# A change to a kernel

A Trainium2 kernel in Tile. Each change is traced through the code before it is run; then its result is given, and at the end why.

## The inputs

From the reference program:

~~~python
D_MODEL = 1024
BATCH = 1
SEQ = 256
DEPTH = 1
CHUNK = 64
HEAD_DIM = 64
N_BRANCH = 4
BRANCH_WIDTH = D_MODEL // N_BRANCH
CONV_WIDTH = 3
SC_WIDTH = BRANCH_WIDTH
SB_HEADS = BRANCH_WIDTH // HEAD_DIM
SB_WIDTH = SB_HEADS * HEAD_DIM
SB_BLOCK = 128
RW_HEADS = BRANCH_WIDTH // HEAD_DIM
RW_WIDTH = RW_HEADS * HEAD_DIM
RW_DECAY_LORA = 64
RW_A_LORA = 64
RW_GATE_LORA = 128
RW_GN_EPS = 64e-5
RW_DECAY_SCALE = math.exp(-0.5)
SG_GROUPS = 4
SG_WIDTH = BRANCH_WIDTH
SG_GROUP_WIDTH = SG_WIDTH // SG_GROUPS
SG_CHUNK = 128
D_FF = ((8 * D_MODEL // 3 + 127) // 128) * 128
RMS_EPS = 1e-6
LN_EPS = 1e-5
SC_OFF = 0
SB_OFF = SC_OFF + 3 * SC_WIDTH
RW_OFF = SB_OFF + 3 * SB_WIDTH
RW_COLS = 3 * RW_WIDTH + RW_DECAY_LORA + RW_A_LORA + RW_GATE_LORA
SG_OFF = RW_OFF + RW_COLS
GATE_OFF = SG_OFF + 2 * SG_WIDTH
IN_COLS = GATE_OFF + N_BRANCH * D_MODEL
DEPTH_2 = 2
N_A = DEPTH_2 // 2
N_B = DEPTH_2 - N_A
MIX_WIDTH = D_MODEL
MEM_LEN = 256
MEM_HEADS = 4
SWA_KV_HEADS = 4
EPS = 1e-6
def setup_inputs(seed=0):
    out = dict(first_inputs(seed))
    for name, value in second_inputs(seed + 1).items():
        if name != "x":
            out[name + "_2"] = value
    return out
def setup_inputs(seed=0):
    import zlib
    import numpy as np
    out = dict(_drawn_inputs(seed))
    spreads = {}
    factors = {'gate_b': 3.319,
     'rw_w2': 3.731,
     'rw_a0': 6.818,
     'rw_k_k': 8.0,
     'rw_k_a': 6.116,
     'rw_gn_g': 6.726,
     'rw_gn_b': 8.0,
     'sg_ln_g': 8.0,
     'sg_ln_b': 29.939,
     'sg_b': 5.686,
     'norm_mix_2': 4.231,
     'pool_scale_2': 4.195,
     'kv_norm_2': 8.0,
     'k_norm_2': 21.74,
     'q_norm_2': 22.258,
     'mem_norm_2': 8.0,
     'mem_q_norm_2': 8.0,
     'mem_k_norm_2': 8.0,
     'sinks_2': 64.0,
     'norm_mlp_2': 5.162}
    for name, (base, spread) in spreads.items():
        noise = np.random.default_rng([zlib.crc32(name.encode()), seed]).standard_normal(out[name].shape)
        drawn = base * np.exp(spread * noise) if base else spread * noise
        out[name] = jnp.asarray(drawn.astype(out[name].dtype))
    for name, factor in factors.items():
        out[name] = (out[name] * factor).astype(out[name].dtype)
    return out
~~~

## The kernel

This version passes the check below. Parts that the changes do not touch are left out, as marked.

~~~python
import math
from contextlib import ExitStack
import numpy as np
import concourse.bass as bass
from concourse import mybir
F32 = mybir.dt.float32
F32R = mybir.dt.float32r
I32 = mybir.dt.int32
AF = mybir.ActivationFunctionType
ALU = mybir.AluOpType
AX = mybir.AxisListType
P = 128
T = 256
D = 1024
KT = D // P
NFF = 2816 // P
NFF2 = 4096 // P
CH = 64
RMS_EPS = 1e-6
LN_EPS = 1e-5
GN_EPS = 64e-5
DECAY = math.exp(-0.5)
BIG = 1e30
LEVELS = (2, 4, 8, 16, 32)
WINDOWS = (2, 4, 8, 16)
POOL_BLOCKS = ((0, 0), (1, 0), (0, 1), (1, 1), (2, 1), (1, 2), (2, 2))
SWA_PAIRS = ((0, 3), (1, 4), (2, 5), (6, 9), (7, 10), (8, 11))
SLOPES = [2.0 ** (-8.0 * (h + 1) / 12.0) for h in range(12)]
def _constants():
# ... lines 30 to 37 left out
    mix = [
# ... lines 39 to 42 left out
        ("chunk", np.tile((np.arange(T) % CH != 0) * 1.0, (P, 1))),
# ... lines 44 to 63 left out
    tt = np.arange(P)
# ... lines 65 to 70 left out
def _pack(parts, dtype):
    offs, cols, at = {}, [], 0
    for name, a in parts:
        a = np.ascontiguousarray(a, dtype=dtype)
        offs[name] = (at, at + a.shape[1])
        at += a.shape[1]
        cols.append(a)
    return offs, np.ascontiguousarray(np.concatenate(cols, axis=1))
COFF, CARR, CDT = {}, {}, {}
# ... lines 80 to 82 left out
PARAM_COLS = [
# ... lines 84 to 93 left out
NPV = _at
def build(tc, I, out):
# ... lines 96 to 98 left out
        def __init__(self, engine):
            self.engine = engine
        def __getattr__(self, name):
            f = getattr(self.engine, name)
            def call(*a, **k):
                ins = f(*a, **k)
                if stepping[0] and hasattr(ins, "ins"):
                    tc.keep_in_program_order(ins)
                return ins
            return call
    V, S, G, TE = nc.vector, nc.scalar, nc.gpsimd, Pinned(nc.tensor)
    ctx = ExitStack()
    def pool(name, psum=False):
        kw = {"space": bass.MemoryType.PSUM} if psum else {}
        return tc.tile_pool(name=name, bufs=1, **kw)
    uid = [0]
    hp = [30]
    def nm(base):
        uid[0] += 1
        return f"{base}_{uid[0]}"
# ... lines 119 to 123 left out
    def psum_mm():
        return ps.tile([P, 512], F32, name=nm("mm"), tag="mm", bufs=3)
    def psum(f):
        tag, n = {"M": ("sa", 3), "A": ("sa", 3), "B": ("sb", 2)}[f]
        return ps.tile([P, 512], F32, name=nm("ps"), tag=tag, bufs=n)
    def t8():
        return ap8.tile([P, KT, T], F32, name=nm("a8"), tag="a8", bufs=4)
    def tok8():
        return ap8.tile([P, 2, D], F32, name=nm("a8"), tag="a8", bufs=4)
    class Pair:
        def __init__(self, h, l):
            self.h, self.l = h, l
        def __getitem__(self, i):
            return Pair(self.h[i], self.l[i])
    def pair(make):
        return Pair(make(), make())
    def pair8(p=None, tag="a8", bufs=4):
        return pair(lambda: (p or ap8).tile([P, KT, T], F32R, name=nm(tag), tag=tag, bufs=bufs))
    def scr(shape, name, f="M", bufs=None):
        small = shape[-1] < 64
        tag = name if bufs else ("t" if small else "s") + f
        n = bufs or (16 if small else {"M": 6, "A": 6, "B": 4}[f])
        return sp.tile(shape, F32, name=nm(name), tag=tag, bufs=n)
    def load_split(src, kt, n=256, tag="w", bufs=4, size=1024):
        raw = wp.tile([P, size], F32, name=nm("raw"), tag=tag + "raw", bufs=bufs)
        wh = wp.tile([P, size], F32R, name=nm("wh"), tag=tag + "h", bufs=bufs)
        wl = wp.tile([P, size], F32R, name=nm("wl"), tag=tag + "l", bufs=bufs)
        m = kt * n
        nc.sync.dma_start(out=raw[:, :m].rearrange("p (k n) -> p k n", n=n), in_=src)
        with tc.high_priority(offset=hp[0]):
            S.copy(wh[:, :m], raw[:, :m])
            V.tensor_tensor(out=wl[:, :m], in0=raw[:, :m], in1=wh[:, :m].bitcast(F32), op=ALU.subtract)
        return Pair(*(z[:, :m].rearrange("p (k n) -> p k n", n=n) for z in (wh, wl)))
    def mm3(o, a, b, first, last):
        TE.matmul(o, a.h, b.h, start=first, stop=False)
        TE.matmul(o, a.h, b.l, start=False, stop=False)
        TE.matmul(o, a.l, b.h, start=False, stop=last)
    def late(ins):
        tc.keep_in_program_order(ins)
    def urgent():
        return tc.high_priority(offset=40)
    def ft(x, k):
        return x[k] if isinstance(x, list) else x[:, k]
    side = []
    def tick():
        stepping[0] = True
        for entry in list(side):
            entry[2] += entry[1]
            while entry[2] >= 1 and entry in side:
                entry[2] -= 1
                if next(entry[0], entry) is entry:
                    side.remove(entry)
        stepping[0] = False
    def beside(g, wait=0, rate=0.5):
        entry = [g, rate, 1 - rate * (1 + wait)]
        side.append(entry)
        return entry
    def finish(*entries):
        for entry in entries or list(side):
            if entry in side:
                side.remove(entry)
                for _ in entry[0]:
                    pass
    def both(gs, wait=0):
        for i, g in enumerate(gs):
            beside(g, wait + i)
    def fm_block(src, x, kt=KT, pre=None, bank=psum_mm, first_half=None):
        o = [bank()[:, :T] for _ in range(2)]
        n = 2 if pre else 4
        for a in range(0, kt, n):
            b = min(a + n, kt)
            w = pre[a // n] if pre else load_split(src[:, a:b], b - a)
            if a and first_half:
                finish(first_half)
            for j in range(2):
                c = slice(j * P, j * P + P)
                for k in range(a, b):
                    mm3(o[j], w[:, k - a, c], ft(x, k), k == 0, k == kt - 1)
                tick()
        return o
    def tm_block(src, x):
        o = [psum_mm()[:, :T] for _ in range(2)]
        for a in range(0, KT, 4):
            w = load_split(src[:, a : a + 4], 4)
            for j in range(2):
                c = slice(j * P, j * P + P)
                for k in range(a, a + 4):
                    mm3(o[j], ft(x, k)[:, c], w[:, k - a], k == 0, k == KT - 1)
                tick()
        return o
    def wide_block(src, x, kt):
        o = [psum_mm() for _ in range(2)]
        for a in range(0, kt, 2):
            w = load_split(src[:, a : a + 2], 2, 512)
            for j in range(2):
                c = slice(j * P, j * P + P)
                for k in range(a, a + 2):
                    mm3(o[j], ft(x, k)[:, c], w[:, k - a], k == 0, k == kt - 1)
                tick()
        return o
    def features(h, ks, use, f="M"):
        for k0 in ks[::2]:
            o = psum(f)
            for i in range(4):
                k, j = k0 + i // 2, i % 2
                TE.transpose(o[:, i * P : i * P + P], h[:, j, k * P : k * P + P], ident)
            for k in (k0, k0 + 1):
                use(k, o[:, (k - k0) * T : (k - k0) * T + T])
            yield
    def split(x, src):
        S.copy(x.h, src)
        V.tensor_tensor(out=x.l, in0=src, in1=x.h.bitcast(F32), op=ALU.subtract)
    def split_scaled(x, src, g):
        S.mul(x.h, src, g)
        V.scalar_tensor_tensor(out=x.l, in0=src, scalar=g, in1=x.h.bitcast(F32), op0=ALU.mult, op1=ALU.subtract)
    def stt(o, a, sc, b, op0=ALU.mult, op1=ALU.add):
        return V.scalar_tensor_tensor(out=o, in0=a, scalar=sc, in1=b, op0=op0, op1=op1)
    def tt(o, a, b, op=ALU.mult):
        return V.tensor_tensor(out=o, in0=a, in1=b, op=op)
    def ts(o, a, s1, s2=None, op0=ALU.mult, op1=None):
        if s2 is None:
            V.tensor_scalar(out=o, in0=a, scalar1=s1, scalar2=None, op0=op0)
        else:
            return V.tensor_scalar(out=o, in0=a, scalar1=s1, scalar2=s2, op0=op0, op1=op1)
    def squares(x, f="M", pin=False):
        acc = scr([P, T], "ssa", f)
        for k in range(KT):
            sq = acc if k == 0 else scr([P, T], "ssq", f)
            i = S.activation(out=sq, in_=ft(x, k), func=AF.Square)
            if k:
                tt(acc, acc, sq, ALU.add)
            elif pin:
                late(i)
        return acc
    def token_sums(o, acc):
        for j in range(2):
            TE.matmul(o[:, j : j + 1], acc[:, j * P : j * P + P], ones[:, 0:1], start=True, stop=True)
        return o
    def power(r, z=None):
        G.tensor_tensor(out=r, in0=r if z is None else z, in1=mhalf[:, : r.shape[-1]], op=ALU.pow)
    def mean_sq(sqs, f="M", dst=None):
        r = scr([P, 2], "msq", f) if dst is None else dst
        ts(r, token_sums(psum(f)[:, 0:2], sqs), 1.0 / D, RMS_EPS, ALU.mult, ALU.add)
        return r
    class TokenSums:
        def __init__(self, name):
            self.ss = cp.tile([P, 2, 2], F32, name=nm("ss" + name), tag="ss", bufs=3)
        def add(self, z, j, cb):
            sq = scr([P, 512], "sqw", bufs=1)
            S.activation(out=sq, in_=z, func=AF.Square, accum_out=self.ss[:, j, cb : cb + 1])
        def mean(self, dst=None):
            r = scr([P, 2], "msq") if dst is None else dst
            tt(r, self.ss[:, :, 0], self.ss[:, :, 1], ALU.add)
            ts(r, r, 1.0 / D, RMS_EPS, ALU.mult, ALU.add)
            return r
    def spread(r, f="M"):
        o = psum(f)[:, :T]
        for j in range(2):
            TE.matmul(o[:, j * P : j * P + P], r[:, j : j + 1].to_broadcast([P, P]), ident, start=True, stop=True)
        return o
    def spread_sb(r, dst=None, f="M"):
        s = scr([P, T], "rstd", bufs=1) if dst is None else dst
        S.copy(s, spread(r, f))
        return s
    def head_sums(sq, f, o=None, at=0):
        o = psum(f) if o is None else o
        for j in range(2):
            TE.matmul(o[:, at + 2 * j : at + 2 * j + 2], sq[:, j * P : j * P + P], bones[:, 0:P:64],
                      start=True, stop=True)
        return o
    def widen_heads(tmp, r):
        late(V.tensor_copy(tmp, r.rearrange("p (k o) -> p k o", o=1).to_broadcast([P, r.shape[-1], 64])))
    def spread_heads(tmp, n, f):
        o = psum(f)[:, : n * P]
        for j in range(2):
            for k in range(n // 2):
                i = j * n + 2 * k
                TE.matmul(o[:, k * T + j * P : k * T + j * P + P], flat(tmp[:, i : i + 2]), ident,
                          start=True, stop=True)
        return o
    def together(*parts):
        parts = list(parts)
        while parts:
            parts = [g for g in parts if next(g, parts) is not parts]
            yield
    def load_const(p, key):
        t = p.tile([P, CARR[key].shape[1]], CDT[key], name=nm(key), tag=key)
        nc.sync.dma_start(out=t, in_=I[key])
        return lambda name: t[:, COFF[key][name][0] : COFF[key][name][1]]
    def flat(z):
        return z.rearrange("p a b -> p (a b)")
    def over(z, n):
        return z.rearrange("p (o k) -> p o k", o=1).to_broadcast([P, n, z.shape[-1]])
    pv = cp.tile([P, NPV], F32, name="pv")
    nc.sync.dma_start(out=pv, in_=I["pv"])
    FIRST = ((0, 1), (1, 2), (2, 4), (4, 6), (6, 8))
    xT = t8()
    for a, b in FIRST:
        nc.scalar.dma_start(out=xT[:, a:b], in_=I["xT"][:, a:b])
    def pvec(name, a=0, b=None):
        lo, hi = PV[name]
        return pv[:, lo + a : hi if b is None else lo + b]
    S.preload_act_table(AF.Sigmoid)
    mhalf = cp.tile([P, 8], F32, name="mhalf")
    G.memset(mhalf, -0.5)
    cold = scr([P, T], "cold")
    V.memset(cold, 0.0)
    o = psum_mm()[:, :T]
    for _ in range(7):
        TE.matmul(o, cold[:, :P], cold, start=True, stop=True)
    ph1 = ExitStack()
    m1 = ph1.enter_context(pool("m1"))
    def mt(shape, name, dt=F32, tag=None, bufs=1):
        return m1.tile(shape, dt, name=nm(name), tag=tag or name, bufs=bufs)
    def q2(name, f, dt=F32, shape=(P, 2, T)):
        return m1.tile(list(shape), dt, name=nm(name), tag="q" + f, bufs={"A": 16, "B": 10}[f])
    xp = pair8()
    z_first = {b: psum("M") for b in (3, 1)}
    for a, b in FIRST:
        for k in range(a, b):
            split_scaled(xp[:, k], xT[:, k], pvec("mix_norm_g", k, k + 1))
        for z, o in z_first.items():
            w = load_split(I["w_in"][6 + z][:, a:b], b - a)
            for j in range(2):
                for k in range(a, b):
                    mm3(o[:, j * T : j * T + T], w[:, k - a, j * P : j * P + P], xp[:, k], k + j == 0, k + j == KT)
    CB = load_const(cp, "cb")
    ident, bones, ones = CB("ident"), CB("bones"), CB("ones")
    rtok, rs = cp.tile([P, 2], F32, name="rtok"), scr([P, T], "rstd", bufs=1)
    def input_norm():
        sqs = squares(xT, pin=True)
        yield
        yield
        yield
        power(rtok, mean_sq(sqs, "B"))
        yield
        spread_sb(rtok, rs, "B")
    beside(input_norm(), 0, 1.0)
    omu = mt([P, 8], "omu")
    ts(omu, pvec("rw_mu"), -1.0, 1.0, ALU.mult, ALU.add)
    oka = mt([P, 2], "oka")
    ts(oka, pvec("rw_k_a"), -1.0, 1.0, ALU.mult, ALU.add)
    zq = [None] * 4
    def shifted(b, o):
        zq[b] = q2("zl", "A")
        for j in range(2):
            n = 2 * b + j
            z = scr([P, T], "zr")
            with urgent():
                tt(z, o[j], rs)
            S.mul(zq[b][:, j], z, omu[:, n : n + 1])
            stt(zq[b][:, j, 1:], z[:, : T - 1], pvec("rw_mu", n, n + 1), zq[b][:, j, 1:])
    for b in (0, 2):
        o = fm_block(I["w_in"][6 + b], xp)
        if b == 0:
            finish()
            for z in (3, 1):
                shifted(z, [z_first[z][:, j * T : j * T + T] for j in range(2)])
            wlo = q2("wlo", "A")
            nc.sync.dma_start(out=wlo, in_=I["lora"])
            CM = load_const(m1, "cm")
            CI = load_const(m1, "ci")
        shifted(b, o)
    r2, k2_, v2, xx = zq
    yh = {}
    def y_pair(name, f):
        yh[name] = pair(lambda: q2("y" + name, f, F32R))
        return yh[name]
    def rwkv():
        sig, av, gv = q2("sig", "A"), q2("av", "A"), q2("gv", "A")
        sgx = scr([P, T], "sgx", "A")
        S.activation(out=sgx, in_=xx[:, 1], func=AF.Sigmoid)
        th = scr([P, T], "th", "A")
        S.activation(out=th[0:64], in_=xx[0:64, 0], func=AF.Tanh)
        yield
        ow, oa, og_ = psum("A"), psum("A"), psum("A")
        for j in range(2):
            c = slice(j * P, j * P + P)
            jt = slice(j * T, j * T + T)
            TE.matmul(ow[:, jt], wlo[0:64, 0, c], th[0:64], start=True, stop=True)
            TE.matmul(oa[:, jt], wlo[64:128, 0, c], xx[64:128, 0], start=True, stop=True)
            TE.matmul(og_[:, jt], wlo[:, 1, c], sgx, start=True, stop=True)
        for j in range(2):
            jt = slice(j * T, j * T + T)
            S.activation(out=sig[:, j], in_=ow[:, jt], func=AF.Sigmoid, bias=pvec("rw_w0", j, j + 1))
            S.activation(out=av[:, j], in_=oa[:, jt], func=AF.Sigmoid, bias=pvec("rw_a0", j, j + 1))
        S.copy(flat(gv), og_)
        yield
        sraw, scum = q2("sraw", "A", shape=(P, 8, CH)), q2("scum", "A", shape=(P, 8, CH))
        for j in range(2):
            V.tensor_tensor_scan(out=flat(sraw[:, 4 * j : 4 * j + 4]), data0=CM("chunk"), data1=sig[:, j],
# ... lines 415 to 420 left out
        kkr, sq = q2("kkr", "A"), q2("sq", "A")
        for j in range(2):
            S.mul(kkr[:, j], k2_[:, j], pvec("rw_k_k", j, j + 1))
        S.activation(out=sq, in_=kkr, func=AF.Square)
# ... lines 425 to 435 left out
        S.activation(out=ex, in_=ex, func=AF.Exp, scale=-DECAY)
        S.activation(out=flat(epos), in_=flat(scum), func=AF.Exp, scale=DECAY)
        S.activation(out=eneg, in_=scum, func=AF.Exp, scale=-DECAY)
        S.activation(out=gfac[:, 0:7], in_=gfac[:, 0:7], func=AF.Exp, scale=-DECAY)
# ... lines 440 to 464 left out
        for b in range(2):
# ... lines 466 to 476 left out
            X, Y, PX = (q2(n, "A", shape=(P, 4, P)) for n in ("X", "Y", "PX"))
# ... lines 478 to 494 left out
            def half(z, w):
                return z.rearrange("p (n w m) -> p n w m", w=2, m=m)[:, :, w]
            def half4(z, w):
                return z.rearrange("p h (n w m) -> p h n w m", w=2, m=m)[:, :, :, w]
            def packed(o):
                return o[:, :256].rearrange("p (h n m) -> p h n m", h=4, m=m)
            def lmask(name):
                return CI(name).rearrange("p (o n m) -> p o n m", o=1, m=m).to_broadcast([P, 4, nb, m])
            def level(b, lhs, rhs, w):
                o = psum("A")
                for h in range(4):
                    TE.matmul(o[:, 64 * h : 64 * h + 64], lhs[:, h], half(rhs[:, h], w), start=True, stop=True)
                return packed(o)
# ... lines 508 to 585 left out
        gnb, sq = q2("gnb", "A"), q2("sq", "A")
# ... lines 587 to 593 left out
        S.activation(out=sq, in_=yt, func=AF.Square)
# ... lines 595 to 623 left out
    def gated_output(name, br, first=False):
        b = yh[name]
        for cb in range(2):
# ... lines 627 to 643 left out
            tick()
    def scaled_keys(dst, z, gain, f):
        sq = scr([P, T], "ssq", f)
        S.activation(out=sq, in_=z, func=AF.Square)
        S.mul(dst, z, gain)
        return sq
    def head_factor(r, sums, m, f):
        two = lambda y: y.rearrange("p (o a) -> p o a", o=2)
        stt(two(r), m.rearrange("p (a o) -> p a o", o=1).to_broadcast([P, 2, 2]), 64.0 * RMS_EPS, two(sums))
        power(r)
    def normed_keys(dst, sq, f, m):
        yield
        r = scr([P, 4], "rk4", f)
        head_factor(r, head_sums(sq, f)[:, 0:4], m, f)
        yield
        wide = scr([P, 4, 64], "rkx", f)
        widen_heads(wide, r)
        yield
        tt(dst, dst, spread_heads(wide, 2, f))
    mem_gain = cp.tile([P, 2], F32, name="mem_gain")
    stt(mem_gain, pvec("mem_k_norm_2"), 8.0, pvec("mem_q_norm_2"), ALU.mult, ALU.mult)
    swa_gain = cp.tile([P, 1], F32, name="swa_gain")
    stt(swa_gain, pvec("k_norm_2"), 8.0, pvec("q_norm_2"), ALU.mult, ALU.mult)
    mkv = [(cp.tile([P, 2, T], F32, name=f"mk{l}"), cp.tile([P, 2, 256], F32, name=f"mv{l}")) for l in range(2)]
    mmem, rmem = cp.tile([P, 2], F32, name="mmem"), cp.tile([P, 2], F32, name="rmem")
    hm = []
    memT = t8()
    def memory_norm():
        nc.sync.dma_start(out=memT, in_=I["memT"])
        for _ in range(6):
            yield
        sqs = squares(memT, "B")
        for _ in range(6):
            yield
        power(rmem, mean_sq(sqs, "B", mmem))
        yield
    def memory(l):
        if l == 0:
            t = [mt([P, 4, T], "mem", F32R, "at", 4) for _ in range(4)]
            hm.append([Pair(*(t[2 * i + k // 4][:, k % 4] for i in range(2))) for k in range(KT)])
        else:
            t = [q2("mem", "A", F32R) for _ in range(8)]
            hm.append([Pair(*(t[4 * i + k // 2][:, k % 2] for i in range(2))) for k in range(KT)])
        for k in range(KT):
            split_scaled(hm[l][k], memT[:, k], pvec("mem_norm_2", 8 * l + k, 8 * l + k + 1))
            yield
    def memory_keys(l):
        o = fm_block(I["w_mkv"][l, 0], hm[l])
        return [scaled_keys(mkv[l][0][:, j], o[j], mem_gain[:, l : l + 1], "B") for j in range(2)]
    def memory_keys_norm(l, sqs):
        return together(*(normed_keys(mkv[l][0][:, j], sqs[j], "B", mmem) for j in range(2)))
    def memory_values(l):
        o = tm_block(I["w_mkv"][l, 1], hm[l])
        for j in range(2):
            S.mul(mkv[l][1][:, j], o[j], rmem[:, j : j + 1])
    rw = beside(rwkv(), 0, 0.6)
    bsb, csb, cx, ac = (q2(n, "B") for n in ("bsb", "csb", "cx", "ac"))
    for dst, blk in ((bsb, 0), (csb, 1), (cx, 2)):
        o = fm_block(I["w_in"][blk], xp)
        with urgent():
            for j in range(2):
                tt(dst[:, j], o[j], rs)
    tt(cx, cx, csb)
    for j in range(2):
        S.mul(ac[:, j], cx[:, j], pvec("sc_conv_w", 4 + j, 5 + j))
        stt(ac[:, j, 1:], cx[:, j, : T - 1], pvec("sc_conv_w", 2 + j, 3 + j), ac[:, j, 1:])
        stt(ac[:, j, 2:], cx[:, j, : T - 2], pvec("sc_conv_w", j, j + 1), ac[:, j, 2:])
    tt(ac, ac, bsb)
    split(y_pair("sc", "B"), ac)
    sgb = mt([P, 2, P], "sgb")
    nc.sync.dma_start(out=sgb, in_=I["sgb"])
    wm, lngb = q2("sgw", "B", shape=(P, 4, P)), q2("lngb", "B")
    nc.sync.dma_start(out=wm, in_=I["sgw"])
    nc.sync.dma_start(out=lngb, in_=I["lngb"])
    tt(wm, wm, over(CM("tril"), 4))
    ug, vg = q2("ug", "B"), q2("vg", "B")
    o = fm_block(I["w_in"][10], xp)
    with urgent():
        for j in range(2):
            tt(ug[:, j], o[j], rs)
    S.activation(out=ug, in_=ug, func=AF.Gelu_apprx_tanh)
    o = tm_block(I["w_in"][11], xp)
    for j in range(2):
        S.activation(out=vg[:, j], in_=o[j], func=AF.Gelu_apprx_tanh, scale=rtok[:, j : j + 1])
    def spatial():
        y = y_pair("sg", "B")
        mvs = []
        for n in range(2):
            bst = scr([P, 6], "bst", "B")
            V.bn_stats(out=bst, in_=vg[:, n])
            mv = scr([P, 2], "mv", "B")
            V.bn_aggr(out=mv, in_=bst)
            ts(mv[:, 1:2], mv[:, 1:2], LN_EPS, op0=ALU.add)
            power(mv[:, 1:2])
            mvs.append(mv)
        yield
        for n, mv in enumerate(mvs):
            late(ts(vg[:, n], vg[:, n], mv[:, 0:1], mv[:, 1:2], ALU.subtract, ALU.mult))
            tt(vg[:, n], vg[:, n], lngb[:, 0])
            tt(vg[:, n], vg[:, n], lngb[:, 1], ALU.add)
        for n in range(2):
            yield
            o = psum("B")
            for g in range(4):
                TE.matmul(o[64 * (g % 2) : 64 * (g % 2) + 64, (g // 2) * P : (g // 2) * P + P],
                          vg[:, n, 64 * g : 64 * g + 64], wm[:, g], start=True, stop=True)
            nt = slice(n * P, n * P + P)
            mx = scr([P, 2, P], "mx", "B")
            tt(mx, o[:, :T].rearrange("p (j t) -> p j t", j=2), sgb, ALU.add)
            tt(mx, mx, ug[:, :, nt])
            split(y[:, :, nt], mx)
    sg = beside(spatial(), 0, 1.0)
    zero = mt([P, 1], "zero")
    G.memset(zero, 0.0)
    qbd = [q2("qbd", "B") for _ in range(2)]
    for z in qbd:
        G.memset(z, 0.0)
    o = fm_block(I["w_in"][3], xp)
    with urgent():
        for j in range(2):
            tt(qbd[j][0:64, 0], o[j][0:64], rs[0:64])
            tt(qbd[j][64:128, 1], o[j][64:128], rs[64:128])
    finish(sg)
    kT_ = q2("kT", "B")
    o = fm_block(I["w_in"][4], xp)
    with urgent():
        for j in range(2):
            tt(kT_[:, j], o[j], rs)
    vtm = q2("vtm", "B")
    o = tm_block(I["w_in"][5], xp)
    with urgent():
        for j in range(2):
            S.mul(vtm[:, j], o[j], rtok[:, j : j + 1])
    def sb_weights(o, nh, nk):
        beta, keep, incl = (q2(n, "B", shape=(P, 512)) for n in ("beta", "keep", "incl"))
        S.activation(out=beta, in_=o, func=AF.Sigmoid, scale=0.125)
        S.activation(out=keep, in_=o, func=AF.Sigmoid, scale=-0.125)
        b3, k3 = (z.rearrange("p (h k) -> p h k", h=nh)[:, :, nk - P :] for z in (beta, keep))
        tt(b3, b3, over(CM("sbm"), nh))
        tt(k3, k3, over(CM("sbi"), nh), ALU.max)
        for h in range(nh):
            hk = slice(h * nk, h * nk + nk)
            V.tensor_tensor_scan(out=incl[:, hk][:, ::-1], data0=keep[:, hk][:, ::-1], data1=zero.to_broadcast([P, nk]),
                                 initial=1.0, op0=ALU.mult, op1=ALU.add)
        tt(beta[:, :511], beta[:, :511], incl[:, 1:])
        return beta
    def sb_transposed(w):
        o = psum("B")
        for i in range(4):
            TE.transpose(o[:, i * P : i * P + P], w[:, i * P : i * P + P], ident)
        wT = q2("wT", "B", shape=(P, 512))
        S.copy(wT, o)
        return wT
    def stick_breaking():
        o = psum("B")
        for j in range(2):
            for h in range(2):
                TE.matmul(o[:, (2 * j + h) * P : (2 * j + h + 1) * P], qbd[j][:, h, :P], kT_[:, j, :P],
                          start=True, stop=True)
        w = sb_weights(o, 4, P)
# ... lines 804 to 838 left out
    def memories():
        yield from memory(0)
        yield from memory(1)
# ... lines 842 to 859 left out
    memory_values(0)
    r = sums.mean()
    power(r)
    ksq = memory_keys(1)
    finish()
    xn = tok8()
    for j in range(2):
        late(S.mul(xn[:, j], x2[:, j], r[:, j : j + 1]))
    xp = pair8()
    def normalised_features():
        yield from features(xn, range(KT), lambda k, z: split_scaled(xp[:, k], z, pvec("ffn_norm_g", k, k + 1)))
    nf = beside(normalised_features(), 0, 1.0)
    memory_values(1)
    finish(nf)
    beside(memory_keys_norm(1, ksq))
    ph1.close()
    phb = ExitStack()
    bp = phb.enter_context(pool("bp"))
    bands = bp.tile([P, 4, 2 * T], F32R, name="bands")
    ph2 = ExitStack()
    fp = ph2.enter_context(pool("fp"))
    ff = pair(lambda: fp.tile([P, NFF, T], F32R, name=nm("ff")))
    def conv3(o, n):
        a = scr([P, T], "cv", "A")
        tap = lambda i: pvec("ffn_conv_w", 44 * i + n, 44 * i + n + 1)
        S.mul(a, o, tap(2))
        stt(a[:, 1:], o[:, : T - 1], tap(1), a[:, 1:])
        stt(a[:, 2:], o[:, : T - 2], tap(0), a[:, 2:])
        return a
    for n in range(NFF):
        o = fm_block(I["w_up"][n], xp)
        ga, va = conv3(o[0], n), conv3(o[1], NFF + n)
        S.activation(out=ga, in_=ga, func=AF.Silu)
        tt(va, va, ga)
        split(ff[:, n], va)
        if n in (4, 8):
            i = n // 4 - 1
            raw = bp.tile([P, 4, 256], F32, name=nm("raw"), tag="raw")
            nc.sync.dma_start(out=raw, in_=I["bands"][:, i])
            for a in range(2):
                S.copy(bands[:, 2 * i + a], flat(raw[:, 2 * a : 2 * a + 2]))
    gf = pvec("final_norm_g")
    gm = cp.tile([P, KT], F32, name="gm")
    tt(gm, gf, pvec("norm_mix_2", 0, 8))
    gp = pair8()
    x3, y3 = tok8(), x2
    gfb = fp.tile([P, D], F32, name="gfb")
    nc.sync.dma_start(out=gfb, in_=I["gfb"])
    sums3, sumsy = TokenSums("x3"), TokenSums("y3")
    gm_split = lambda k, z: split_scaled(gp[:, k], z, gm[:, k : k + 1])
    for cb in range(2):
        o = wide_block(I["w_dn"][cb], ff, NFF)
        c = slice(512 * cb, 512 * cb + 512)
        for j in range(2):
            with urgent():
                tt(x3[:, j, c], o[j], x2[:, j, c], ALU.add)
        tf = beside(features(x3, range(4 * cb, 4 * cb + 4), gm_split), 1, 1.0)
        for j in range(2):
            sums3.add(x3[:, j, c], j, cb)
# ... lines 919 to 921 left out
    def final_norms():
        r1, r2, m2 = (cp.tile([P, 2], F32, name=n) for n in ("r1", "r2", "m2"))
        sums3.mean(r1)
        ts(r2, r1, RMS_EPS)
        tt(m2, sumsy.ss[:, :, 0], sumsy.ss[:, :, 1], ALU.add)
        stt(m2, m2, 1.0 / D, r2)
        power(r1)
        power(r2, m2)
        return r1, r2, m2
    def q_heads(p, z, f, bufs=2):
        qb = p.tile([P, T], F32, name=nm("qb"), tag="qb" + f, bufs=bufs)
        sq = p.tile([P, T], F32, name=nm("qsq"), tag="qsq" + f, bufs=bufs)
        S.activation(out=sq, in_=z, func=AF.Square)
        S.copy(qb, z)
        return qb, sq
    def attend(p, f, dst, q, m, kT, vt, vh, swa=None):
        qb, sq = q
# ... lines 939 to 946 left out
        sc = p.tile([P, 2, 2 * T], F32, name=nm("sc"), tag="sc" + f)
# ... lines 948 to 987 left out
        for a in range(2):
            o = psum(f)
            pieces = [(s, tb) for s in range(2) for tb in range(2) if (s + 1) * P <= nks[tb]]
            for i, (s, tb) in enumerate(pieces):
                TE.transpose(o[:, i * P : i * P + P], sc[:, a, tb * T + s * P : tb * T + s * P + P], ident)
            n = len(pieces) * P
            pT = p.tile([P, 512], F32, name=nm("pT"), tag="pT" + f, bufs=2)
# ... lines 995 to 1001 left out
        for s in range(2):
            n = T if s == 0 or swa is None else P
            for a in range(2):
                TE.matmul(o[hs[a], T - n :], vt[:, s, vh[a] * 64 : vh[a] * 64 + 64], pTs[a][:, s * T : s * T + n],
                          start=(s == 0), stop=(s == 1))
        split(dst, o)
    def mem_attention(p, l, qs, m, y):
        return [attend(p, "AB"[j], y[:, 6 + j], qs[j], m, mkv[l][0][:, j], mkv[l][1], (2 * j, 2 * j + 1)) for j in range(2)]
    def mlp(h, hp_, sums, l, use, tf):
        ph = ExitStack()
        p = ph.enter_context(pool(nm("mlp")))
        u = pair(lambda: p.tile([P, NFF2, T], F32R, name=nm("u")))
        rs2 = p.tile([P, 2], F32, name=nm("rs2"), tag="rs2")
        V.reciprocal(rs2, sums.mean())
        for nb in range(NFF2 // 2):
            o = fm_block(I["w_up2"][l, nb], hp_, first_half=None if nb else tf)
            for j in range(2):
                n = 2 * nb + j
                r = scr([P, T], "rl", "A")
                S.activation(out=r, in_=o[j], func=AF.Relu)
                sq = scr([P, T], "rq", "A")
                tt(sq, r, r)
                split(u[:, n], sq)
        hn = tok8()
        tf = None
        for cb in range(2):
            o = wide_block(I["w_dn2"][l, cb], u, NFF2)
            c = slice(512 * cb, 512 * cb + 512)
            for j in range(2):
                with urgent():
                    stt(hn[:, j, c], o[j], rs2[:, j : j + 1], h[:, j, c])
            tf = use(hn, cb)
        ph.close()
        return hn, tf
    def out_half(l, a, y, h, hn, done=None):
        tf = None
        for cb in range(2):
            o = wide_block(I["w_out2"][l, cb, :, a : a + 4], [y[:, a + k] for k in range(4)], 4)
            c = slice(512 * cb, 512 * cb + 512)
            for j in range(2):
                with urgent():
                    tt(hn[:, j, c], o[j], h(j, c), ALU.add)
            if done:
                tf = done(hn, cb)
        return tf
    def to_mlp(l):
        sums, g = TokenSums("h"), pair8()
        use = lambda k, z: split_scaled(g[:, k], z, pvec("norm_mlp_2", 8 * l + k, 8 * l + k + 1))
        def done(hn, cb):
            tf = beside(features(hn, range(4 * cb, 4 * cb + 4), use), 1, 1.0)
            for j in range(2):
                sums.add(hn[:, j, 512 * cb : 512 * cb + 512], j, cb)
            return tf
        return g, sums, done
    hp[0] = 10
    ph3 = ExitStack()
    pp = ph3.enter_context(pool("pp"))
    CQ = load_const(pp, "cq")
    y = pair8(pp, "y", 2)
    uh, ul = (pp.tile([P, 2, 768], F32R, name=n) for n in ("uh", "ul"))
    dp = pair(lambda: pp.tile([P, 6, T], F32R, name=nm("dp")))
    o = fm_block(I["w_in2"][0, 3], gp, first_half=tf)
    qs = [q_heads(pp, o[j], "AB"[j], 1) for j in range(2)]
    W0 = WINDOWS[-1]
    mains = tm_block(I["w_in2"][0, 2], gp)
    r1, r2, m2 = final_norms()
    att = mem_attention(pp, 0, qs, m2, y)
    def pool_tile(n):
        ws = [WINDOWS[(n * P + 64 * a) // 192] for a in range(2)]
        inv = pp.tile([P, T], F32, name=nm("inv"), tag="inv", bufs=2)
        G.tensor_copy(inv[:, W0:], CQ("invw")[:, n : n + 1].to_broadcast([P, T - W0]))
        G.tensor_copy(inv[:, :W0], CQ("invc")[:, n * W0 : n * W0 + W0])
        o = psum_mm()
        parts = [(ws[0], slice(0, P))] if ws[0] == ws[1] else [(ws[a], slice(64 * a, 64 * a + 64)) for a in range(2)]
        for i, (w, ch) in enumerate(parts):
            for tb in range(2):
                band = bands[:, WINDOWS.index(w), tb * T : tb * T + T]
                for z in (uh, ul):
                    TE.matmul(o[:, i * T : i * T + T], z[:, tb, n * P : n * P + P], band,
                              start=(tb == 0 and z is uh), stop=(tb == 1 and z is ul))
        dd = scr([P, T], "dd")
        for i, (w, ch) in enumerate(parts):
            z = o[ch, i * T : i * T + T]
            tt(dd[ch], z, inv[ch])
        split(dp[:, n], dd)
    def main_block(nb, o=None):
        o = o or tm_block(I["w_in2"][0, nb], gp)
        for tb in range(2):
            cs, rc = slice(256 * nb, 256 * nb + 256), r2[:, tb : tb + 1]
            S.mul(uh[:, tb, cs], o[tb], rc)
            stt(ul[:, tb, cs], o[tb], rc, uh[:, tb, cs].bitcast(F32), ALU.mult, ALU.subtract)
    def pool_product(g):
        w = load_split(I["pool"][g], 8, P)
        for n in range(3):
            ks = [i for i, (k, m) in enumerate(POOL_BLOCKS) if m == n]
            o = psum_mm()[:, :T]
            for i in ks:
                k = 3 * g + POOL_BLOCKS[i][0]
                mm3(o, w[:, i], dp[:, k], i == ks[0], i == ks[-1])
            m = 3 * g + n
            split_scaled(y[:, m], o, pvec("pool_scale_2", m, m + 1))
    def residual(j, c):
        S.mul(y3[:, j, c], y3[:, j, c], r1[:, j : j + 1])
        return y3[:, j, c]
    main_block(2, mains)
    both(att, 1)
    def tiles(ns):
        yield
        for n in ns:
            pool_tile(n)
            if n % 2 == 0:
                yield
    beside(tiles((5, 4, 3, 2)))
    main_block(1)
    main_block(0)
    pool_product(1)
    tick()
    pool_tile(1)
    pool_tile(0)
    finish()
    h1 = tok8()
    out_half(0, 4, y, residual, h1)
    pool_product(0)
    g, sums, done = to_mlp(0)
    tf = out_half(0, 0, y, lambda j, c: h1[:, j, c], h1, done)
    ph3.close()
    phb.close()
    kvp = []
    sums2 = TokenSums("h2")
    kv_split = lambda k, z: split_scaled(kvp[0][:, k], z, pvec("kv_norm_2", k, k + 1))
    def after_mlp(hn, cb):
        kvp.extend([] if kvp else [pair8()])
        tf = beside(features(hn, range(4 * cb, 4 * cb + 4), kv_split), 1, 1.0)
        for j in range(2):
            sums2.add(hn[:, j, 512 * cb : 512 * cb + 512], j, cb)
        return tf
    h2, tf = mlp(h1, g, sums, 0, after_mlp, tf)
    ph4 = ExitStack()
    wa = ph4.enter_context(pool("wa"))
    CS = load_const(wa, "cs")
    snk = wa.tile([P, 12], F32, name="snk")
    nc.gpsimd.dma_start(out=snk, in_=I["sinks"])
    bq = pair8(wa, "bq", 2)
    kn = wa.tile([P, 2, T], F32, name="kn")
    o = fm_block(I["w_kv"][0], kvp[0], first_half=tf)
    ksq = [scaled_keys(kn[:, j], o[j], swa_gain, "B") for j in range(2)]
    mtok, rtok = wa.tile([P, 2], F32, name="mtok"), wa.tile([P, 2], F32, name="rtok")
    def kv_norm():
        power(rtok, sums2.mean(mtok))
        yield
    beside(kv_norm(), 1)
    qf = beside(features(h2, range(KT), lambda k, z: split_scaled(bq[:, k], z, pvec("norm_mix_2", 8 + k, 9 + k)), "B"))
    o = tm_block(I["w_kv"][1], kvp[0])
    vt = wa.tile([P, 2, 256], F32, name="vt")
    for j in range(2):
        S.mul(vt[:, j], o[j], rtok[:, j : j + 1])
    beside(together(*(normed_keys(kn[:, j], ksq[j], "B", mtok) for j in range(2))))
    finish(qf)
    y = pair8(wa, "y", 2)
    def queries(nb):
        o = fm_block(I["w_in2"][1, nb], bq)
        return [q_heads(wa, o[j], "AB"[j]) for j in range(2)]
    def windowed(nb, qs):
        def one(j):
            n = 2 * nb + j
            heads = SWA_PAIRS[n]
            return attend(wa, "AB"[j], y[:, n], qs[j], mtok, kn[:, n // 3], vt,
                          (heads[0] // 3, heads[1] // 3),
                          {"bias": [CS(f"bias{h}") for h in heads], "sinks": snk[:, 2 * n : 2 * n + 2]})
        return [one(0), one(1)]
    qs = queries(0)
    for nb in range(3):
        both(windowed(nb, qs), 0)
        qs = queries(nb + 1)
    tick()
    tick()
    both(mem_attention(wa, 1, qs, mtok, y), 0)
    h3 = tok8()
    out_half(1, 0, y, lambda j, c: h2[:, j, c], h3)
    finish()
    g, sums, done = to_mlp(1)
    tf = out_half(1, 4, y, lambda j, c: h3[:, j, c], h3, done)
    ph4.close()
    def store(hn, cb):
        for j in range(2):
            c = slice(512 * cb, 512 * cb + 512)
            (nc.sync, nc.scalar)[j].dma_start(out=out[:, j, c], in_=hn[:, j, c])
    mlp(h3, g, sums, 1, store, tf)
    ctx.close()
def _host_arrays(i):
    i = {k: np.ascontiguousarray(v) for k, v in i.items()}
    def fm(a):
        return np.ascontiguousarray(a.T.reshape(-1, P, a.shape[0]).transpose(1, 0, 2))
    def blocks(w, c=256):
        k, n = w.shape
        return np.ascontiguousarray(w.reshape(k // P, P, n // c, c).transpose(2, 1, 0, 3))
    def cols(v):
        return v.reshape(-1, P).T
    def twice(v):
        return np.concatenate([v, v]).reshape(P, 1)
    def pairs(a, axis):
        n = a.shape[axis]
        head = lambda h: a[:, 64 * h : 64 * h + 64] if axis else a[64 * h : 64 * h + 64]
        parts = [head(h) for pr in SWA_PAIRS for h in pr]
        parts.append(a[:, 768:] if axis else a[768:])
        return np.concatenate(parts, axis=axis)
    A = {}
# ... lines 1209 to 1258 left out
def kernel(**inputs):
# ... lines 1260 to 1264 left out
    I = {
        name: nc.dram_tensor("in_" + name, a.shape, mybir.dt.from_np(a.dtype), kind="ExternalInput").ap()
        for name, a in arrays.items()
    }
    out = nc.dram_tensor("out_h", (P, 2, D), F32, kind="ExternalOutput").ap()
# ... lines 1270 to 1275 left out
~~~

## The check

Each version is built for the chip and then run in the instruction-level simulator with its race detector on. The run must end, and the outputs must be finite and agree with the reference within bounds. A version can fail by a data race, a semaphore race, a deadlock, NaN or inf, wrong values, a read of memory that it has not written, or a refusal by the build. The simulator fills memory that was never written with NaN and refuses most reads of bytes that still belong to an earlier tile. Tile gives a tile its slot at its first write; tiles of one tag take their slots in the order in which the code first writes them, while other ready work may be reordered; a deadlock over slots is found when the kernel is built.

## Change 1, to the kernel above

~~~diff
--- before.py
+++ after.py
@@ -187,29 +187,42 @@
     def both(gs, wait=0):
         for i, g in enumerate(gs):
             beside(g, wait + i)
-    def fm_block(src, x, kt=KT, pre=None, bank=psum_mm, first_half=None):
-        o = [bank()[:, :T] for _ in range(2)]
-        n = 2 if pre else 4
-        for a in range(0, kt, n):
-            b = min(a + n, kt)
-            w = pre[a // n] if pre else load_split(src[:, a:b], b - a)
-            if a and first_half:
+    def fm_part(o, w, x, a, b, kt=KT):
+        for j in range(2):
+            c = slice(j * P, j * P + P)
+            for k in range(a, b):
+                mm3(o[:, j * T : j * T + T], w[:, k - a, c], ft(x, k), k + j == 0, k + j == kt)
+            tick()
+    def tm_part(o, w, x, a, b):
+        for j in range(2):
+            c = slice(j * P, j * P + P)
+            for k in range(a, b):
+                mm3(o[:, j * T : j * T + T], ft(x, k)[:, c], w[:, k - a], k + j == 0, k + j == KT)
+            tick()
+    def fm_block(src, x):
+        o = psum_mm()
+        for a in (0, 4):
+            fm_part(o, load_split(src[:, a : a + 4], 4), x, a, a + 4)
+        return o
+    def fm_blocks(srcs, x, first_half):
+        os_ = [psum_mm() for _ in range(2)]
+        for a in (0, 4):
+            if a:
                 finish(first_half)
-            for j in range(2):
-                c = slice(j * P, j * P + P)
-                for k in range(a, b):
-                    mm3(o[j], w[:, k - a, c], ft(x, k), k == 0, k == kt - 1)
-                tick()
-        return o
+            for o, src in zip(os_, srcs):
+                fm_part(o, load_split(src[:, a : a + 4], 4), x, a, a + 4)
+                if a:
+                    yield o
+        for src in srcs[2:]:
+            yield fm_block(src, x)
+    def halves(o):
+        return [o[:, :T], o[:, T:]]
+    def pairs(o):
+        return o.rearrange("p (j t) -> p j t", j=2)
     def tm_block(src, x):
-        o = [psum_mm()[:, :T] for _ in range(2)]
-        for a in range(0, KT, 4):
-            w = load_split(src[:, a : a + 4], 4)
-            for j in range(2):
-                c = slice(j * P, j * P + P)
-                for k in range(a, a + 4):
-                    mm3(o[j], ft(x, k)[:, c], w[:, k - a], k == 0, k == KT - 1)
-                tick()
+        o = psum_mm()
+        for a in (0, 4):
+            tm_part(o, load_split(src[:, a : a + 4], 4), x, a, a + 4)
         return o
     def wide_block(src, x, kt):
         o = [psum_mm() for _ in range(2)]
@@ -343,10 +356,7 @@
         for k in range(a, b):
             split_scaled(xp[:, k], xT[:, k], pvec("mix_norm_g", k, k + 1))
         for z, o in z_first.items():
-            w = load_split(I["w_in"][6 + z][:, a:b], b - a)
-            for j in range(2):
-                for k in range(a, b):
-                    mm3(o[:, j * T : j * T + T], w[:, k - a, j * P : j * P + P], xp[:, k], k + j == 0, k + j == KT)
+            fm_part(o, load_split(I["w_in"][6 + z][:, a:b], b - a), xp, a, b)
     CB = load_const(cp, "cb")
     ident, bones, ones = CB("ident"), CB("bones"), CB("ones")
     rtok, rs = cp.tile([P, 2], F32, name="rtok"), scr([P, T], "rstd", bufs=1)
@@ -364,21 +374,23 @@
     oka = mt([P, 2], "oka")
     ts(oka, pvec("rw_k_a"), -1.0, 1.0, ALU.mult, ALU.add)
     zq = [None] * 4
+    def scaled(dst, o):
+        with urgent():
+            tt(dst, pairs(o), over(rs, 2))
     def shifted(b, o):
         zq[b] = q2("zl", "A")
+        z = q2("zr", "B")
+        scaled(z, o)
         for j in range(2):
             n = 2 * b + j
-            z = scr([P, T], "zr")
-            with urgent():
-                tt(z, o[j], rs)
-            S.mul(zq[b][:, j], z, omu[:, n : n + 1])
-            stt(zq[b][:, j, 1:], z[:, : T - 1], pvec("rw_mu", n, n + 1), zq[b][:, j, 1:])
+            S.mul(zq[b][:, j], z[:, j], omu[:, n : n + 1])
+            stt(zq[b][:, j, 1:], z[:, j, : T - 1], pvec("rw_mu", n, n + 1), zq[b][:, j, 1:])
     for b in (0, 2):
         o = fm_block(I["w_in"][6 + b], xp)
         if b == 0:
             finish()
             for z in (3, 1):
-                shifted(z, [z_first[z][:, j * T : j * T + T] for j in range(2)])
+                shifted(z, z_first[z])
             wlo = q2("wlo", "A")
             nc.sync.dma_start(out=wlo, in_=I["lora"])
             CM = load_const(m1, "cm")
@@ -688,21 +700,18 @@
             split_scaled(hm[l][k], memT[:, k], pvec("mem_norm_2", 8 * l + k, 8 * l + k + 1))
             yield
     def memory_keys(l):
-        o = fm_block(I["w_mkv"][l, 0], hm[l])
+        o = halves(fm_block(I["w_mkv"][l, 0], hm[l]))
         return [scaled_keys(mkv[l][0][:, j], o[j], mem_gain[:, l : l + 1], "B") for j in range(2)]
     def memory_keys_norm(l, sqs):
         return together(*(normed_keys(mkv[l][0][:, j], sqs[j], "B", mmem) for j in range(2)))
     def memory_values(l):
-        o = tm_block(I["w_mkv"][l, 1], hm[l])
+        o = halves(tm_block(I["w_mkv"][l, 1], hm[l]))
         for j in range(2):
             S.mul(mkv[l][1][:, j], o[j], rmem[:, j : j + 1])
     rw = beside(rwkv(), 0, 0.6)
     bsb, csb, cx, ac = (q2(n, "B") for n in ("bsb", "csb", "cx", "ac"))
     for dst, blk in ((bsb, 0), (csb, 1), (cx, 2)):
-        o = fm_block(I["w_in"][blk], xp)
-        with urgent():
-            for j in range(2):
-                tt(dst[:, j], o[j], rs)
+        scaled(dst, fm_block(I["w_in"][blk], xp))
     tt(cx, cx, csb)
     for j in range(2):
         S.mul(ac[:, j], cx[:, j], pvec("sc_conv_w", 4 + j, 5 + j))
@@ -717,12 +726,9 @@
     nc.sync.dma_start(out=lngb, in_=I["lngb"])
     tt(wm, wm, over(CM("tril"), 4))
     ug, vg = q2("ug", "B"), q2("vg", "B")
-    o = fm_block(I["w_in"][10], xp)
-    with urgent():
-        for j in range(2):
-            tt(ug[:, j], o[j], rs)
+    scaled(ug, fm_block(I["w_in"][10], xp))
     S.activation(out=ug, in_=ug, func=AF.Gelu_apprx_tanh)
-    o = tm_block(I["w_in"][11], xp)
+    o = halves(tm_block(I["w_in"][11], xp))
     for j in range(2):
         S.activation(out=vg[:, j], in_=o[j], func=AF.Gelu_apprx_tanh, scale=rtok[:, j : j + 1])
     def spatial():
@@ -758,19 +764,16 @@
     qbd = [q2("qbd", "B") for _ in range(2)]
     for z in qbd:
         G.memset(z, 0.0)
-    o = fm_block(I["w_in"][3], xp)
+    o = halves(fm_block(I["w_in"][3], xp))
     with urgent():
         for j in range(2):
             tt(qbd[j][0:64, 0], o[j][0:64], rs[0:64])
             tt(qbd[j][64:128, 1], o[j][64:128], rs[64:128])
     finish(sg)
     kT_ = q2("kT", "B")
-    o = fm_block(I["w_in"][4], xp)
-    with urgent():
-        for j in range(2):
-            tt(kT_[:, j], o[j], rs)
+    scaled(kT_, fm_block(I["w_in"][4], xp))
     vtm = q2("vtm", "B")
-    o = tm_block(I["w_in"][5], xp)
+    o = halves(tm_block(I["w_in"][5], xp))
     with urgent():
         for j in range(2):
             S.mul(vtm[:, j], o[j], rtok[:, j : j + 1])
@@ -887,7 +890,7 @@
         stt(a[:, 2:], o[:, : T - 2], tap(0), a[:, 2:])
         return a
     for n in range(NFF):
-        o = fm_block(I["w_up"][n], xp)
+        o = halves(fm_block(I["w_up"][n], xp))
         ga, va = conv3(o[0], n), conv3(o[1], NFF + n)
         S.activation(out=ga, in_=ga, func=AF.Silu)
         tt(va, va, ga)
@@ -1013,15 +1016,12 @@
         u = pair(lambda: p.tile([P, NFF2, T], F32R, name=nm("u")))
         rs2 = p.tile([P, 2], F32, name=nm("rs2"), tag="rs2")
         V.reciprocal(rs2, sums.mean())
-        for nb in range(NFF2 // 2):
-            o = fm_block(I["w_up2"][l, nb], hp_, first_half=None if nb else tf)
-            for j in range(2):
-                n = 2 * nb + j
-                r = scr([P, T], "rl", "A")
-                S.activation(out=r, in_=o[j], func=AF.Relu)
-                sq = scr([P, T], "rq", "A")
-                tt(sq, r, r)
-                split(u[:, n], sq)
+        for nb, o in enumerate(fm_blocks([I["w_up2"][l, nb] for nb in range(NFF2 // 2)], hp_, tf)):
+            r = p.tile([P, 2 * T], F32, name=nm("rl"), tag="rl", bufs=2)
+            S.activation(out=r, in_=o, func=AF.Relu)
+            sq = p.tile([P, 2 * T], F32, name=nm("sq"), tag="sq", bufs=2)
+            tt(sq, r, r)
+            split(u[:, 2 * nb : 2 * nb + 2], pairs(sq))
         hn = tok8()
         tf = None
         for cb in range(2):
@@ -1060,10 +1060,15 @@
     y = pair8(pp, "y", 2)
     uh, ul = (pp.tile([P, 2, 768], F32R, name=n) for n in ("uh", "ul"))
     dp = pair(lambda: pp.tile([P, 6, T], F32R, name=nm("dp")))
-    o = fm_block(I["w_in2"][0, 3], gp, first_half=tf)
-    qs = [q_heads(pp, o[j], "AB"[j], 1) for j in range(2)]
+    o, mains = psum_mm(), psum_mm()
+    for a in (0, 4):
+        if a:
+            finish(tf)
+        fm_part(o, load_split(I["w_in2"][0, 3][:, a : a + 4], 4), gp, a, a + 4)
+        if a:
+            qs = [q_heads(pp, z, "AB"[j], 1) for j, z in enumerate(halves(o))]
+        tm_part(mains, load_split(I["w_in2"][0, 2][:, a : a + 4], 4), gp, a, a + 4)
     W0 = WINDOWS[-1]
-    mains = tm_block(I["w_in2"][0, 2], gp)
     r1, r2, m2 = final_norms()
     att = mem_attention(pp, 0, qs, m2, y)
     def pool_tile(n):
@@ -1085,7 +1090,7 @@
             tt(dd[ch], z, inv[ch])
         split(dp[:, n], dd)
     def main_block(nb, o=None):
-        o = o or tm_block(I["w_in2"][0, nb], gp)
+        o = halves(o or tm_block(I["w_in2"][0, nb], gp))
         for tb in range(2):
             cs, rc = slice(256 * nb, 256 * nb + 256), r2[:, tb : tb + 1]
             S.mul(uh[:, tb, cs], o[tb], rc)
@@ -1143,7 +1148,13 @@
     nc.gpsimd.dma_start(out=snk, in_=I["sinks"])
     bq = pair8(wa, "bq", 2)
     kn = wa.tile([P, 2, T], F32, name="kn")
-    o = fm_block(I["w_kv"][0], kvp[0], first_half=tf)
+    o, vo = psum_mm(), psum_mm()
+    for a in (0, 4):
+        if a:
+            finish(tf)
+        fm_part(o, load_split(I["w_kv"][0][:, a : a + 4], 4), kvp[0], a, a + 4)
+        tm_part(vo, load_split(I["w_kv"][1][:, a : a + 4], 4), kvp[0], a, a + 4)
+    o, vo = halves(o), halves(vo)
     ksq = [scaled_keys(kn[:, j], o[j], swa_gain, "B") for j in range(2)]
     mtok, rtok = wa.tile([P, 2], F32, name="mtok"), wa.tile([P, 2], F32, name="rtok")
     def kv_norm():
@@ -1151,15 +1162,14 @@
         yield
     beside(kv_norm(), 1)
     qf = beside(features(h2, range(KT), lambda k, z: split_scaled(bq[:, k], z, pvec("norm_mix_2", 8 + k, 9 + k)), "B"))
-    o = tm_block(I["w_kv"][1], kvp[0])
     vt = wa.tile([P, 2, 256], F32, name="vt")
     for j in range(2):
-        S.mul(vt[:, j], o[j], rtok[:, j : j + 1])
+        S.mul(vt[:, j], vo[j], rtok[:, j : j + 1])
     beside(together(*(normed_keys(kn[:, j], ksq[j], "B", mtok) for j in range(2))))
     finish(qf)
     y = pair8(wa, "y", 2)
     def queries(nb):
-        o = fm_block(I["w_in2"][1, nb], bq)
+        o = halves(fm_block(I["w_in2"][1, nb], bq))
         return [q_heads(wa, o[j], "AB"[j]) for j in range(2)]
     def windowed(nb, qs):
         def one(j):
~~~

### Trace

**Step 1. The diff, hunk by hunk.**
- Block helpers: `fm_block` and `tm_block` now fill one PSUM tile [P, 512] of tag "mm" (3 slots) instead of two; `fm_part`, `tm_part`, `fm_blocks`, `halves` and `pairs` are new.
- First projections: the `z_first` loop calls `fm_part`, which also ticks.
- `scaled` and `shifted`: one [P, 2, T] product per block; "zr" moves to tag "qB" (10 slots).
- Memory keys and values, `bsb`/`csb`/`cx`, `ug`, `vg`, `qbd`, `kT_`, `vtm`, `w_up`: these use `halves` or `scaled`.
- `mlp`: iterates over `fm_blocks`; "rl" and "sq" are [P, 512] in pool p, 2 slots each.
- Second layer start: `w_in2` blocks 3 and 2 interleave in two banks; `main_block` takes `halves`.
- KV section: `w_kv` 0 and 1 interleave in `o` and `vo`, and the later `tm_block(I["w_kv"][1], kvp[0])` is removed.
- `queries`: `halves`.

**Step 2. Do the start flags in one shared bank keep both halves?** `fm_part` passes `k + j == 0, k + j == kt`. With kt=8, a=0: j=0,k=0 starts; j=0,k=1..3 do not; j=1,k=0 gives 1, so no start. At a=4: j=0 reaches 4..7 and never 8; j=1,k=7 gives 8 and stops. The single start clears the has_written bits of the whole bank over all four quadrants, since M=128. The Trainium skill, on PSUM, allows start only on the first matmul in the bank, with later groups in disjoint columns overwriting where bits are clear. Columns 0:256 and 256:512 are disjoint. In `mm3` the second and third products have start=False, and TensorE matmuls complete in program order. `tm_part` has the same arithmetic with KT. The sums are right.

**Step 3. Can interleaving disturb an open group?** `os_` in `fm_blocks`, `o`/`mains` and `o`/`vo` are separate tiles of 2 KiB each, so separate banks. A start in one cannot clear the other. Ticks insert transposes into tags "sa" and "sb", again other banks.

**Step 4. Do three "mm" slots suffice?** In `fm_blocks` the first write order is os_[0], os_[1]. os_[0] is yielded after its second half and evacuated by the Relu; os_[1] follows; the third block takes the third slot. `main_block(1)` holds one bank while `pool_tile` takes one inside a tick, at most two where it used to be three. `mains` stays open until `main_block(2, mains)`, with no further "mm" tile needed in the printed lines between. No cycle over slots appears.

**Step 5. Does the first half read features too early?** For a=0 `fm_blocks` reads x[:, 0:4]. Those come from the cb=0 `features` entry: wait 1, rate 1.0, count starts at -1. The four ticks of the next `wide_block` give 0, then a step, a step, and exhaustion. The k=4..7 entry is closed by `finish(first_half)` before a=4. `finish(None)` walks `(None,)`, which is not in `side`, and does nothing. For `gp` the cb=1 `wide_block` over 22 tiles ticks 22 times, ample.

**Step 6. Are the new operands legal?** `tt(dst, pairs(o), over(rs, 2))` has shapes [P,2,256] for all three, one PSUM input and one SBUF input on VectorE. `split(u[:, 2*nb : 2*nb+2], pairs(sq))` has [P,2,256] on all operands; `Pair.__getitem__` slices both parts. `S.activation(out=r, in_=o)` reads 512 fp32, one bank. All operands of the qbd writes keep partitions 0:64 or 64:128.

**Step 7. Who writes `rs` and `rtok` in the first phase?** `finish()` runs at b==0 before `shifted(z, z_first[z])`, so `input_norm` has written both. The ticks added in the `z_first` loop meet an empty `side`, as `beside(input_norm(), 0, 1.0)` comes later. Closed.

**Step 8. Space.** `mlp` adds two tags of 2 × 2048 B, which is 8 KiB per partition, beside `u` at 64 KiB. The fp phase and ph1 hold large pools that are closed by then; with about 32 KiB for a8, 48 KiB for weights and roughly 32 KiB for scratch, the sum stays under 208 KiB. Some constants are not visible.

**Step 9. Who writes the second `rtok` before it is read?** The new KV section binds `mtok, rtok = wa.tile(...), wa.tile(...)`, so `rtok` is a fresh tile, not the first-phase one in cp. Its only writer is `power(rtok, sums2.mean(mtok))`, inside the generator `kv_norm`, whose body does not run until advanced. `beside(kv_norm(), 1)` uses rate 0.5, so the count begins at 1 - 0.5 × 2 = 0. One tick gives 0.5, the second gives 1.0 and runs the body. Two ticks are needed.

Before the change, `o = tm_block(I["w_kv"][1], kvp[0])` stood after this `beside` and ticked four times (two values of a, two of j), so `rtok` was written inside it.

After the change the order is `beside(kv_norm(), 1)`, `qf = beside(features(...))`, `vt = wa.tile(...)`, then `S.mul(vt[:, j], vo[j], rtok[:, j : j + 1])`. Neither `beside` calls `next`; it only appends. All eight ticks of the interleaved parts happen before the entry exists. There is no `finish` between: `finish(tf)` is earlier, and `finish(qf)` comes after the multiplications and drains only `qf`. So both multiplications are emitted with `rtok` as scale while no instruction has written it.

**Step 10. Can Tile's ordering rescue the read?** Dependencies follow the emitted order. The later `power(rtok, ...)` is a write after this read, so it cannot feed it. `rtok` gets its slot only at its first write, so the read names a tile with no slot and no data. This holds on every schedule.

**Step 11. Does `mtok` have the same gap?** It is written by `sums2.mean(mtok)` in the same generator and read by `normed_keys` through `head_factor` after that generator's first yield. The `kv_norm` entry stands ahead in `side` and fires on the second tick; the `normed_keys` entry has count 0.5 and fires first on tick one, only to its initial yield, then again on tick three. `mtok` is in time.

**Step 12. Remaining place.** `halves(o or tm_block(...))` tests the truth of a tile instead of a list; no printed line shows a tile being false, so this is a minor doubt.

**Step 13. Forecast.** The packing into one bank, the slot counts and the shapes close. The certain fault is the removed `tm_block`, whose ticks ran `kv_norm`: `rtok` is read before anything writes it. Expected is a refusal of the read of never-written memory; NaN reaching `vt` is the less likely appearance.

Verdict before the run: it reads memory that it has not written, or goes out of bounds (chance of passing: 4 in 100).

### Result

The version read memory that it had not written, or went out of bounds.

~~~text
RuntimeError: Attempt to read data for sbuf tensor rtok_7863 (id: 1082) accessed memory that's potentially conflicting with
  - u_1021_5995 (line 1016, 
~~~

## Trying a fix

Step 9 found this fault: `rtok_7863` (id 1082) is the second `rtok`, and `u_1021_5995`, created at line 1016 in `mlp`, is the tile its unwritten bytes conflict with. The message is cut after that line number. The write must be emitted before both `S.mul` calls.

~~~diff
--- before.py
+++ after.py
@@ -1158,8 +1158,5 @@
     ksq = [scaled_keys(kn[:, j], o[j], swa_gain, "B") for j in range(2)]
     mtok, rtok = wa.tile([P, 2], F32, name="mtok"), wa.tile([P, 2], F32, name="rtok")
-    def kv_norm():
-        power(rtok, sums2.mean(mtok))
-        yield
-    beside(kv_norm(), 1)
+    power(rtok, sums2.mean(mtok))
     qf = beside(features(h2, range(KT), lambda k, z: split_scaled(bq[:, k], z, pvec("norm_mix_2", 8 + k, 9 + k)), "B"))
     vt = wa.tile([P, 2, 256], F32, name="vt")
~~~

The direct call emits the sums into `mtok` and the power into `rtok` before `vt` reads `rtok`; both halves of `sums2` were added in `after_mlp`. No tile or PSUM slot is added, and `normed_keys` keeps its tick count. The remaining risk is a second fault hidden by this one in the later attention or in left-out lines. The other removed or moved tick positions appear sound, so passing is likely. Chance of passing: 88 in 100.

The patched version passed the check.

The pass confirms that issuing the `power` ahead of both `S.mul` calls is enough in the simulator; the patched version was not run on a chip. The patch cures the fault and keeps the hoisted projection. It gives up the side generator, so the sums and the power, which `kv_norm` issued together on the second tick, are now issued at once. Finishing the `kv_norm` entry before the multiplications is another place to mend.

## Why change 1 failed

The rule comes from the code and the checker: a tile's writer must be issued before its reader, and `beside` issues nothing by itself. Before the change, the ticks of the deleted `tm_block` call supplied that order. The printed part of the message names `rtok` and not the instruction, but the two `S.mul` calls are the only reads of this `rtok` that are issued before `kv_norm` runs. A chip would be harmed too: `vt` would be scaled by stale bytes (not run).

The trace in hindsight. The forecast was right, and step 9 decided it. Step 13 is off on the form: "Expected is a refusal of the read of never-written memory". The message instead reports bytes that conflict with an earlier tile. For the same reason step 10 goes too far with "a tile with no slot": the read reached the simulator with an address. Step 4 miscounts with "at most two": one step of `tiles` issues both `pool_tile(5)` and `pool_tile(4)`, so with the bank of `main_block(1)` all three "mm" slots can be in use, which still fits. The pass of the patched version settles for this check the doubt of step 12 about `o or tm_block(...)`, the rough space sum of step 8, and the shared-bank flags and slots of steps 2 to 4, all of which that version keeps.

To carry over. When a block of matmuls is moved or removed in a kernel whose side generators advance on `tick()`, recount the ticks between each `beside` and the first read of what its generator writes; a `finish` of that entry before the read is also enough.
